# A change to a kernel

A Trainium2 kernel in raw Bass. Each change is traced through the code before it is run; then its result is given, and at the end why.

## The inputs

From the reference program:

~~~python
D_MODEL = 2048
BATCH = 1
SEQ = 256
DEPTH = 1
DEC_BATCH = 8
DEC_SEQ = 8
PAST_LEN = 2048
PAGE_SIZE = 128
D_MIX = 2 * D_MODEL
D_SSM = D_MIX // 2
D_CONV = D_MIX - D_SSM
SSD_HEAD_DIM = 64
SSD_HEADS = D_SSM // SSD_HEAD_DIM
SSD_GROUPS = 4
SSD_REP = SSD_HEADS // SSD_GROUPS
SSD_STATE = 128
SSD_CONV_W = 4
SSD_CHUNK = 128
D_XBC = D_SSM + 2 * SSD_GROUPS * SSD_STATE
CONF_CONV_W = 31
D_FF = 4 * D_MODEL
Z_END = D_SSM
XBC_END = Z_END + D_XBC
DT_END = XBC_END + SSD_HEADS
N_IN = DT_END + 2 * D_CONV
EPS = 1e-6
kernel_name = "hymba_ssd_conformer_sandwich_decoder_step"
_drawn_inputs = setup_inputs
def setup_inputs(seed: int = 0) -> dict:
    key = jax.random.key(seed)
    ks = jax.random.split(key, 24)
    nrm = lambda k, s, sc: jax.random.normal(k, s, jnp.float32) * sc
    dt0 = jnp.exp(jax.random.uniform(ks[8], (DEPTH, SSD_HEADS), jnp.float32) * (math.log(0.1) - math.log(0.001)) + math.log(0.001))
    dt_bias = dt0 + jnp.log(-jnp.expm1(-dt0))
    a_log = jnp.log(jax.random.uniform(ks[9], (DEPTH, SSD_HEADS), jnp.float32, 1.0, 16.0))
    return {
        "x_prompt": nrm(ks[0], (BATCH, SEQ, D_MODEL), 1.0),
        "x_sample": nrm(ks[1], (DEC_BATCH, DEC_SEQ, D_MODEL), 1.0),
        "state_ssm": nrm(ks[2], (DEPTH, DEC_BATCH, SSD_HEADS, SSD_HEAD_DIM, SSD_STATE), 0.3),
        "state_ssd_conv": nrm(ks[3], (DEPTH, DEC_BATCH, SSD_CONV_W - 1, D_XBC), 1.0),
        "state_conformer_conv": nrm(ks[4], (DEPTH, DEC_BATCH, CONF_CONV_W - 1, D_CONV), 0.5),
        "w_in": nrm(ks[5], (DEPTH, D_MODEL, N_IN), D_MODEL ** -0.5),
        "ssd_conv_w": nrm(ks[6], (DEPTH, SSD_CONV_W, D_XBC), SSD_CONV_W ** -0.5),
        "ssd_conv_b": nrm(ks[7], (DEPTH, D_XBC), 0.02),
        "dt_bias": dt_bias,
        "a_log": a_log,
        "d_skip": 1.0 + nrm(ks[10], (DEPTH, SSD_HEADS), 0.1),
        "ssd_norm_w": 1.0 + nrm(ks[11], (DEPTH, D_SSM), 0.05),
        "conf_conv_w": nrm(ks[12], (DEPTH, CONF_CONV_W, D_CONV), CONF_CONV_W ** -0.5),
        "conf_conv_b": nrm(ks[13], (DEPTH, D_CONV), 0.02),
        "conf_norm_w": 1.0 + nrm(ks[14], (DEPTH, D_CONV), 0.05),
        "conf_norm_b": nrm(ks[15], (DEPTH, D_CONV), 0.02),
        "w_out": nrm(ks[16], (DEPTH, D_MIX, D_MODEL), D_MIX ** -0.5),
        "norm_pre_mix": 1.0 + nrm(ks[17], (DEPTH, D_MODEL), 0.05),
        "norm_post_mix": 1.0 + nrm(ks[18], (DEPTH, D_MODEL), 0.05),
        "norm_pre_mlp": 1.0 + nrm(ks[19], (DEPTH, D_MODEL), 0.05),
        "norm_post_mlp": 1.0 + nrm(ks[20], (DEPTH, D_MODEL), 0.05),
        "w_up": nrm(ks[21], (DEPTH, D_MODEL, D_FF), D_MODEL ** -0.5),
        "w_down": nrm(ks[22], (DEPTH, D_FF, D_MODEL), D_FF ** -0.5),
    }
def setup_inputs(seed=0):
    import zlib
    import numpy as np
    out = dict(_drawn_inputs(seed))
    spreads = {}
    factors = {'conf_conv_b': 3.335, 'conf_norm_b': 6.93}
    for name, (base, spread) in spreads.items():
        noise = np.random.default_rng([zlib.crc32(name.encode()), seed]).standard_normal(out[name].shape)
        drawn = base * np.exp(spread * noise) if base else spread * noise
        out[name] = __import__('jax').numpy.asarray(drawn.astype(out[name].dtype))
    for name, factor in factors.items():
        out[name] = (out[name] * factor).astype(out[name].dtype)
    return out
~~~

## The kernel

This version passes the check below. Parts that the changes do not touch are left out, as marked.

~~~python
from contextlib import ExitStack
import numpy as np
import concourse.bass as bass
from concourse import mybir
F32 = mybir.dt.float32
F32R = mybir.dt.float32r
BF16 = mybir.dt.bfloat16
ALU = mybir.AluOpType
ACT = mybir.ActivationFunctionType
ds = bass.ds
P = 128
D = 2048
NT = D // P
SEQ = 256
NB, DS = 8, 8
TOK = SEQ + NB * DS
HEADS, HD, GROUPS, STATE = 32, 64, 4, 128
D_XBC = D + 2 * GROUPS * STATE
NX = D_XBC // P
# ... lines 20 to 24 left out
PEXT = HALO + SEQ
SEXT = HALO + DS
VLEN = PEXT + NB * SEXT
XPEXT = XHALO + SEQ
XSEXT = XHALO + DS
XLEN = XPEXT + NB * XSEXT
VNEW = HALO + NB * DS
XNEW = XHALO + NB * XHALO
# ... lines 33 to 44 left out
class Steps:
    def __init__(self, sem):
        self.sem, self.at, self.made = sem, 0, 0
    def inc(self, ins):
        ins.then_inc(self.sem, 1)
        self.at = self.at + 1
        self.made += 1
        return self.at
# ... lines 53 to 59 left out
def build(nc, x_prompt, x_sample, state_ssm, state_ssd_conv, state_conf, w_in, ssd_conv_w, ssd_conv_b,
# ... lines 61 to 63 left out
    with ExitStack() as ctx:
# ... lines 65 to 87 left out
        xb = place("xb", [P, NX, TOK], at=ar + NT * VLEN)
# ... lines 89 to 92 left out
        sst = place("sst", [NB * XHALO, D_XBC], at=ar + 15360)
# ... lines 94 to 101 left out
        bm = place("bm", [P, NB, P], at=sc + 1024)
        xd = place("xd", [P, 3, P], at=sc + 2048)
        xdd = place("xdd", [P, 3, P], at=sc + 2432)
        h0t = place("h0t", [P, NB, P], at=sc + 2816)
        pst = place("pst", [P, P], at=sc + 3840)
        s0s = place("s0s", [P, P], at=sc + 3968)
# ... lines 108 to 127 left out
        blk = place("blk", [P, NB])
# ... lines 129 to 135 left out
        xs = place("xs", [P, NX, NB * XHALO])
# ... lines 137 to 155 left out
        h0 = place("h0", [P, 2, NB, P], at=sm + 640)
        hout = place("hout", [P, NB, P], at=sm + 2688)
        ecb = place("ecb", [P, 192], at=sm + 3712)
        hts = place("hts", [P, P], at=sm + 3904)
        ysum = place("ysum", [P, TOK], at=sm + 4032)
        gss = place("gss", [P, GROUPS, TOK], at=sm + 4352)
# ... lines 162 to 175 left out
        ps = ctx.enter_context(nc.psum_tensor("ps", [P, 8, 512], F32))
# ... lines 177 to 183 left out
        dve_step, pool_step = sem("dve_step"), sem("pool_step")
# ... lines 185 to 211 left out
        xtile_trans, xd_ready, seg_done, exp_done, mixw_done = (
            sem("xtile_trans"), sem("xd_ready"), sem("seg_done"), sem("exp_done"),
            sem("mixw_done"))
        h0_in = [sem("h0_in0"), sem("h0_in1")]
        h0_trans, h0t_ready, pstart_done, hts_ready = (
            sem("h0_trans"), sem("h0t_ready"), sem("pstart_done"), sem("hts_ready"))
        selt_ready, cb_masked, span_done = sem("selt_ready"), sem("cb_masked"), sem("span_done")
        ecb_mm, ecb_ready, st_done, hnew_done, pst_done, y_done, y_read, g_done = (
            sem("ecb_mm"), sem("ecb_ready"), sem("st_done"), sem("hnew_done"), sem("pst_done"),
# ... lines 221 to 243 left out
        def v_sample(t, n, lo, hi):
            return vx[:, ds(t, n), PEXT:VLEN].rearrange("p n (b j) -> p n b j", b=NB)[:, :, :, lo:hi]
        def v_sample1(t, lo, hi):
            return vx[:, t, PEXT:VLEN].rearrange("p (b j) -> p b j", b=NB)[:, :, lo:hi]
        def seqs(ap):
            return ap.rearrange("p (b j) -> p b j", b=NB)
# ... lines 250 to 257 left out
        def _(sp):
            sp.dma_start(xn[0:NB * DS, 2, :], x_sample.rearrange("b s d -> (b s) d")).then_inc(x_in[2], 16)
# ... lines 260 to 337 left out
        def _(pool):
# ... lines 339 to 349 left out
            v = st.inc(pool.memset(blk[:], 1.0))
# ... lines 351 to 358 left out
            third = seqs(mtri[:, SEQ:TOK])
            v = st.inc(pool.affine_select(out=third, in_=third, compare_op=ALU.is_ge, fill=0.0, base=64,
                                          pattern=[[DS, NB], [1, DS]], channel_multiplier=-1))
            pool.wait_ge(pool_step, v)
            pool.affine_select(out=third, in_=third, compare_op=ALU.is_ge, fill=0.0, base=-64,
                               pattern=[[-DS, NB], [0, DS]], channel_multiplier=1)
            for part in range(3):
                v = st.inc(pool.affine_select(out=sel[:], in_=sel[:], compare_op=ALU.not_equal, fill=1.0,
# ... lines 367 to 369 left out
            v = st.inc(pool.affine_select(out=blk[:], in_=blk[:], compare_op=ALU.is_ge, fill=0.0, base=-64,
                                          pattern=[[-DS, NB]], channel_multiplier=1))
            pool.wait_ge(pool_step, v)
            pool.affine_select(out=blk[:], in_=blk[:], compare_op=ALU.is_ge, fill=0.0, base=64 + DS - 1,
                               pattern=[[DS, NB]], channel_multiplier=-1).then_inc(consts, 1)
# ... lines 375 to 387 left out
            def gather_v(i):
# ... lines 389 to 392 left out
                pool.tensor_copy(vst[:, :, 0:HALO], v_prompt(2 * i, 2, SEQ, PEXT))
# ... lines 394 to 396 left out
            def store_v(i):
                pool.wait_ge(vtok_ready, i + 1)
                pool.dma_start(p_cc[0, 0, :, ds(256 * i, 256)], vtok[0:HALO, :]).then_inc(vout, 16)
                pool.dma_start(s_cc[0, :, HALO - DS:HALO, ds(256 * i, 256)], vtok[HALO:VNEW, :]
                               ).then_inc(vout, 16)
            def sum_tile(j):
# ... lines 403 to 405 left out
                pool.tensor_tensor(msum[:, 0:SEQ], msum[:, 0:SEQ], vx[:, j, 0:SEQ], ALU.add)
                st.inc(pool.tensor_tensor(seqs(msum[:, SEQ:TOK]), seqs(msum[:, SEQ:TOK]),
                                          v_sample1(j, 0, DS), ALU.add))
# ... lines 409 to 434 left out
            pool.dma_start(s_cc[0, :, 0:HALO - DS, :], state_conf[0, :, DS:HALO, :]).then_inc(old_rows, 16)
# ... lines 436 to 490 left out
            def square_tile(i, j):
# ... lines 492 to 494 left out
                if j == 0:
                    st.inc(pool.tensor_tensor(gss[:, i, :], g, g, ALU.mult))
                    return
                v = st.inc(pool.tensor_tensor(sqp[:], g, g, ALU.mult))
                pool.wait_ge(pool_step, v)
                plain()
                st.inc(pool.tensor_tensor(gss[:, i, :], gss[:, i, :], sqp[:], ALU.add))
# ... lines 502 to 515 left out
            v = st.inc(pool.memset(acc2[:], 0.0))
            pool.wait_ge(pool_step, v)
            def square_pair(t0):
                plain()
                v = st.inc(pool.tensor_tensor(sq2[:], mix[:, ds(t0, 2), :], mix[:, ds(t0, 2), :], ALU.mult))
                pool.wait_ge(pool_step, v)
                plain()
                v = st.inc(pool.tensor_tensor(acc2[:], acc2[:], sq2[:], ALU.add))
# ... lines 524 to 529 left out
            pool.tensor_tensor(acc2[:, 0, :], acc2[:, 0, :], acc2[:, 1, :], ALU.add).then_inc(acc_done, 1)
            pool.wait_ge(rms_mm, 2)
            v = st.inc(pool.memset(acc2[:], 0.0))
            pool.wait_ge(pool_step, v)
            for r in range(7):
                pool.wait_ge(read_dve, 32 + r + 1)
                v = st.inc(pool.tensor_tensor(sq2[:], ya[:, 2 * r:2 * r + 2, :], ya[:, 2 * r:2 * r + 2, :],
                                              ALU.mult))
                pool.wait_ge(pool_step, v)
                v = st.inc(pool.tensor_tensor(acc2[:], acc2[:], sq2[:], ALU.add))
                pool.wait_ge(pool_step, v)
            pool.tensor_tensor(acc2[:, 0, :], acc2[:, 0, :], acc2[:, 1, :], ALU.add).then_inc(acc_done, 1)
# ... lines 542 to 545 left out
        def _(act):
# ... lines 547 to 550 left out
            def split(pair, kq, width=256):
# ... lines 552 to 554 left out
                act.activation(whi[:, kq, :, 0:width], raw[:, kq, :, 0:width], ACT.Copy).then_inc(hi_done, 1)
# ... lines 556 to 560 left out
            for r, c in enumerate((2, 0, 1)):
                n = P if c < 2 else NB * DS
# ... lines 563 to 570 left out
                if r == 0:
                    act.wait_ge(pmx_trans, 1)
                    act.activation(pmx[:], ps[:, 4, 480:480 + NT], ACT.Copy).then_inc(pmx_done, 1)
# ... lines 574 to 578 left out
            def first_halves(h):
                if h == 0:
                    act.wait_ge(raw_ready[0], 16)
                act.activation(whi[:, 0, 2 * h:2 * h + 2, :], raw[:, 0, 2 * h:2 * h + 2, :], ACT.Copy
                               ).then_inc(first_hi if h == 0 else hi_done, 1)
            def x_hi(t):
                act.activation(ahi[:, t, :], ps[:, 4 + t % 4, 0:TOK], ACT.Copy, scale=pmx[:, t:t + 1]
                               ).then_inc(ahi_done, 1)
            def x_keep(t):
                act.activation(xt0[:, t, :], ps[:, 4 + t % 4, 0:TOK], ACT.Copy).then_inc(x_copied, 1)
# ... lines 589 to 608 left out
            def conv_states(batch):
                act.wait_ge(xt_stored, 16)
                act.wait_ge(dt_mm, 1)
                for t in range(2 * batch, 2 * batch + 2):
                    act.wait_ge(cst_trans, t + 1)
                    act.activation(v_sample1(t, 0, HALO), ps[:, 7 - 3 * (t % 2), 0:NB * HALO].rearrange(
                        "p (b j) -> p b j", b=NB), ACT.Copy).then_inc(cst_done, 1)
            def xconv_states(h):
                act.wait_ge(sst_trans, h + 1)
                act.activation(xs[:, 12 * h:12 * h + 12, :], ps[:, 5, 0:288].rearrange("p (t r) -> p t r", t=12),
                               ACT.Copy).then_inc(sst_done, 1)
            def dt_part(c):
# ... lines 621 to 633 left out
                if c == 7:
                    act.wait_ge(dt_trans, 1)
                    act.activation(tcol[:], ps[:, 4, 0:288].rearrange("p (c r) -> p c r", c=3), ACT.Copy
# ... lines 637 to 642 left out
            def v_rows(i):
# ... lines 644 to 646 left out
                act.activation(vtok[:], ps[0:VNEW, 5, 0:256], ACT.Copy).then_inc(vtok_ready, 1)
            def conv_begin(j):
# ... lines 649 to 651 left out
                act.activation(vacc()[:, 0:SEQ], vx[:, j, k:k + SEQ], ACT.Identity, scale=w, bias=b)
                act.activation(seqs(vacc()[:, SEQ:TOK]), v_sample1(j, k, k + DS), ACT.Identity, scale=w,
# ... lines 654 to 679 left out
            act.activation(par[:, :, R_CONV:R_CONV + TAPS].rearrange("p t r -> p r t"),
                           ps[:, 5, 0:TAPS * NT].rearrange("p (r t) -> p r t", t=NT), ACT.Copy)
            act.activation(par[:, :, R_VEC:NROW].rearrange("p t r -> p r t"),
                           ps[:, 6, 0:P].rearrange("p (r t) -> p r t", t=NT), ACT.Copy)
            act.activation(sw[:].rearrange("p t r -> p r t"),
                           ps[:, 6, P:P + (XTAPS + 1) * NX].rearrange("p (r t) -> p r t", t=NX), ACT.Copy
                           ).then_inc(par_done, 1)
            act.wait_ge(dt_mm, 1)
            act.activation(dsum[:], ps[:, 4, 0:TOK], ACT.Copy).then_inc(dt_copied, 1)
# ... lines 689 to 692 left out
            def xbc_evac(i, p):
# ... lines 694 to 698 left out
                buf = xe[:, p, :, XPEXT:XLEN].rearrange("p n (b j) -> p n b j", b=NB)
                act.activation(buf[:, :, :, 0:XHALO],
                               xs[:, ds(4 * i + 2 * p, 2), :].rearrange("p n (b j) -> p n b j", b=NB), ACT.Copy)
                act.activation(xe[:, p, :, XHALO:XPEXT], ps[:, 2 * p:2 * p + 2, 0:SEQ], ACT.Copy)
                act.activation(buf[:, :, :, XHALO:XSEXT],
                               ps[:, 2 * p:2 * p + 2, SEQ:TOK].rearrange("p n (b j) -> p n b j", b=NB),
                               ACT.Copy).then_inc(read_act, 1)
# ... lines 706 to 711 left out
            def xbc_silu(i, p):
                act.wait_ge(xconv_done, 2 * i + p + 1)
                for n in range(2):
                    t = 4 * i + 2 * p + n
                    act.activation(xb[:, t, 0:SEQ], xacc(n)[:, 0:SEQ], ACT.Silu)
                    last = act.activation(seqs(xb[:, t, SEQ:TOK]), seqs(xacc(n)[:, XPEXT:XLEN])[:, :, 0:DS],
                                          ACT.Silu)
                last.then_inc(xb_done, 1)
            def x_rows(i):
# ... lines 721 to 723 left out
                act.activation(xtok[:], ps[0:XNEW, 5, :], ACT.Copy).then_inc(xtok_ready, 1)
# ... lines 725 to 762 left out
            def square_group(gg):
                act.wait_ge(cent_done, gg + 1)
                if gg == 3:
                    act.wait_ge(sq_added, 1)
                buf = sqb[gg if gg < 3 else 1]
                act.activation(buf[:, :, 0:SEQ], v_prompt(4 * gg, 4, 0, SEQ), ACT.Square)
                for n in range(4):
                    last = act.activation(seqs(buf[:, n, SEQ:TOK]), v_sample1(4 * gg + n, 0, DS), ACT.Square)
                last.then_inc(sq_ready, 1)
            z(0)
            with act.Fori(1, 3) as i:
                z(i)
            def conf_silu(gg):
                act.wait_ge(cn_done, gg + 1)
                for t in range(4 * gg, 4 * gg + 4):
                    w, b = par[:, t, R_NW:R_NW + 1], par[:, t, R_NB:R_NB + 1]
                    tile = cf[:, t, :]
                    last = act.activation(tile, tile, ACT.Silu, bias=b, scale=w)
                last.then_inc(silu_done, 1)
            act.wait_ge(vout, 2 * 16 * 8)
            act.wait_ge(xout, 2 * 16 * 6)
            for c in range(8):
                ahead(Q_Z, 3, c)
                if c == 2:
                    square_group(0)
                    square_group(1)
                if c == 3:
                    square_group(2)
                    square_group(3)
                    expect_root()
                if c == 5:
                    act.wait_ge(sq_used, 1)
                    root(rb[:], ps[:, 5, 0:TOK])
                if c == 6:
                    z_silu(3, 0)
            conf_silu(0)
            conf_silu(1)
            z_silu(3, 1)
            conf_silu(2)
            def load_h0(T, slot):
                act.dma_start(h0[:, slot], state_ssm[0].rearrange("b (t e) p n -> (e p) t b n", e=2)[:, T]
                              ).then_inc(h0_in[slot], 16)
            def store_h(T):
                act.wait_ge(hnew_done, T + 1)
                act.dma_start(s_ssm[0].rearrange("b (t e) p n -> (e p) t b n", e=2)[:, T], hout[:]
                              ).then_inc(hout_out, 16)
# ... lines 809 to 821 stand in the diff
                act.wait_ge(gn_mm, g + 1)
                act.activation(gss[:, g, :], ps[:, 5, 0:TOK], ACT.Copy).then_inc(gn_kept, 1)
            def gate_root(g):
                act.wait_ge(gn_kept, g + 1)
                act.activation(gss[:, g, :], gss[:, g, :], ACT.Sqrt, bias=eps[:, 0:1], scale=float(GROUPS)
                               ).then_inc(rooted, 1)
            def gate_hi(g):
                act.wait_ge(gn_done, g + 1)
                for t in range(4 * g, 4 * g + 4):
                    act.activation(ghi[:, t, :], zg[:, t, :], ACT.Copy, scale=par[:, t, R_SSD:R_SSD + 1]
                                   ).then_inc(ghi_done, 1)
            def wc(i, final=False):
                for j in range(4):
                    T = 4 * i + j
                    first = isinstance(i, int) and i == 0 and j == 0
                    ahead(Q_WC, i, 2 * j)
                    if j == 0:
                        act.wait_ge(bt_trans, i + 1)
                        act.activation(btok[:], ps[:, 4, 0:384].rearrange("p (c n) -> p c n", c=3), ACT.Copy
                                       ).then_inc(btok_ready, 1)
                    if first:
# ... lines 843 to 849 stand in the diff
                                   ).then_inc(h0t_ready, 1)
                    if not first:
                        act.wait_ge(hnew_done, T)
                    if not (final and j == 3):
                        load_h0(T + 1, (j + 1) % 2)
                    if j == 0 and i >= 2:
                        gate_hi(i - 2)
# ... lines 857 to 869 stand in the diff
                        act.activation(mix[:, ds(4 * i + 2 * p, 2), :], gemm_bank(0), ACT.Copy
                                       ).then_inc(read_act, 1)
                    if j == 1 and i >= 1:
                        gate_root(i - 1)
                    store_h(T)
            act.wait_ge(dt_ready, 1)
            act.wait_ge(xb_done, 12)
            act.wait_ge(msum_done, 1)
            load_h0(0, 0)
            act.wait_ge(cn_done, 4)
            for i in range(3):
                wc(i)
            wc(3, final=True)
            ahead(Q_WS, 0, 0)
            gate_hi(2)
            for c in range(1, 4):
                ahead(Q_WS, 0, c)
            gate_keep(3)
            gate_root(3)
            ahead(Q_WS, 0, 4)
            gate_hi(3)
            for c in range(5, 8):
                ahead(Q_WS, 0, c)
            with act.Fori(1, 4) as i:
                for c in range(8):
                    ahead(Q_WS, i, c)
            expect_root()
            ahead(Q_MLP, 0, 0)
            for n in range(2):
                act.wait_ge(mix_last, n + 1)
                act.activation(sqm[:, n, :], mix[:, NT - 2 + n, :], ACT.Square).then_inc(sqm_done, 1)
            act.wait_ge(rms_mm, 1)
            root(q1[:], ps[:, 4, 0:TOK])
            ahead(Q_MLP, 0, 1)
            def square_x1(g):
                act.activation(sqx[:, 4 * g:4 * g + 4, :], mix[:, 4 * g:4 * g + 4, :], ACT.Square
                               ).then_inc(sqx_done, 1)
            for t in range(NT):
                act.wait_ge(xp_done, t + 1)
                act.activation(ahi[:, t, :], mix[:, t, :], ACT.Copy, scale=par[:, t, R_PREMLP:R_PREMLP + 1]
                               ).then_inc(ahi_done, 1)
                if t % 4 == 3:
                    square_x1(t // 4)
# ... lines 913 to 916 left out
            def hidden(q, i, p):
# ... lines 918 to 921 left out
                act.activation(hhi[:, ds(4 * i + 2 * p, 2), :], hs[:], ACT.Copy).then_inc(hhi_done, 1)
# ... lines 923 to 927 left out
            def scaled(t):
                act.activation(yw[t // 12][:, t % 12, :], ya[:, t, :], ACT.Copy,
                               scale=par[:, t, R_POSTMLP:R_POSTMLP + 1]).then_inc(yw_done, 1)
            def keep_rows(g):
                act.wait_ge(x1_trans, g + 1)
                act.activation(yo[:, 0:2, 512 * g:512 * g + 512], ps[:, 4:6, :], ACT.Copy)
                rows, col = slice(64 * (g % 2), 64 * (g % 2) + 64), 1024 * (g // 2)
                act.activation(yo[rows, 2, col:col + 512], ps[0:64, 6, :], ACT.Copy).then_inc(x1_rows, 1)
# ... lines 936 to 948 left out
            def down(q, i, last=False):
                for c in range(8):
                    if not (last and c >= 6):
                        ahead(q_down(q), i, c)
                    if c % 4 == 3 and isinstance(q, int) and q == 0:
                        p = c // 4
                        act.wait_ge(weights_used, 4 * (q_down(q) + 2 * i + p) + 4)
                        act.activation(ya[:, ds(4 * i + 2 * p, 2), :], gemm_bank(p), ACT.Copy
# ... lines 957 to 988 left out
            for k, (g, c) in enumerate(OUT_BLOCKS):
                if c == 1:
                    act.wait_ge(out_done, k + 1)
                    act.dma_start(y_prompt[0, P:SEQ, 512 * g:512 * g + 512], yo[:, 1, 512 * g:512 * g + 512]
# ... lines 993 to 1001 left out
        def _(dve):
            st = Steps(dve_step)
# ... lines 1004 to 1012 left out
            dve.memset(xn[NB * DS:P, 2, :], 0.0).then_inc(xs_done, 1)
# ... lines 1014 to 1017 left out
            for r, c in enumerate((2, 0, 1)):
                n = P if c < 2 else NB * DS
# ... lines 1020 to 1059 left out
            dve.tensor_tensor(dfold[:], ident[:, 0:2 * HEADS], ident[:, 2 * HEADS:P], ALU.add).then_inc(fold_step, 1)
            dve.wait_ge(fold_step, 1)
            dve.tensor_tensor(dfold[:, 0:HEADS], dfold[:, 0:HEADS], dfold[:, HEADS:2 * HEADS], ALU.add
                              ).then_inc(fold_done, 1)
            def chain(ins):
                dve.wait_ge(dve_step, st.inc(ins))
# ... lines 1066 to 1068 left out
            def dt_part(c):
                if c == 0:
# ... lines 1071 to 1078 left out
                    chain(dve.memset(seqs(hw[:, CUM, SEQ:TOK])[:, :, 0:1], 0.0))
                if c == 1:
                    dve.wait_ge(dt_act, 2)
                    chain(dve.tensor_scalar(row(A), row(E), 2.0, None, ALU.add))
# ... lines 1083 to 1086 left out
                if c == 2:
                    for n in (15, 13, 11, 9, 7, 5, 3):
                        chain(dve.scalar_tensor_tensor(out=row(A), in0=row(A), scalar=1.0 / n, in1=row(S2),
                                                       op0=ALU.add, op1=ALU.mult))
                if c == 3:
                    chain(dve.scalar_tensor_tensor(out=row(A), in0=row(A), scalar=1.0, in1=row(E),
                                                   op0=ALU.add, op1=ALU.mult))
                    chain(dve.scalar_tensor_tensor(out=row(X), in0=row(A), scalar=2.0, in1=row(DTE),
                                                   op0=ALU.mult, op1=ALU.add))
                    chain(dve.tensor_scalar(row(A), row(X), dcol[:, 1:2], -1.0, ALU.mult, ALU.mult))
                    chain(dve.tensor_tensor_scan(out=row(E), data0=row(CUM), data1=row(A), initial=0.0,
                                                 op0=ALU.mult, op1=ALU.add))
# ... lines 1099 to 1103 left out
                    dve.tensor_tensor(seqs(hw[:, DL, SEQ:TOK]),
                                      seqs(hw[:, E, SEQ:TOK])[:, :, DS - 1:DS].to_broadcast([HEADS, NB, DS]),
                                      seqs(hw[:, E, SEQ:TOK]), ALU.subtract).then_inc(dt_dve, 1)
# ... lines 1107 to 1125 left out
            def make_v(i):
                dve.wait_ge(weights_used, 8 if isinstance(i, int) and i == 0 else 4 * (Q_GLU + 2 * i + 1) + 4)
                dve.wait_ge(read_act, i + 1)
                dve.tensor_tensor(v_prompt(2 * i, 2, HALO, PEXT), ps[:, 2:4, 0:SEQ], sg[:, :, 0:SEQ], ALU.mult)
                for n in range(2):
                    last = dve.tensor_tensor(v_sample1(2 * i + n, HALO, SEXT), seqs(ps[:, 2 + n, SEQ:TOK]),
                                             seqs(sg[:, n, SEQ:TOK]), ALU.mult)
# ... lines 1133 to 1136 left out
            def conv(j, c):
# ... lines 1138 to 1141 left out
                acc = (vacc()[:, 0:SEQ], seqs(vacc()[:, SEQ:TOK]))
                for k in range(CUTS[c] - 1, CUTS[c + 1] - 1, -1):
                    src = (vx[:, j, k:k + SEQ], v_sample1(j, k, k + DS))
                    for s in range(2):
                        if k < TAPS - 2:
                            dve.wait_ge(dve_step, part_at[s])
                        ins = dve.scalar_tensor_tensor(
                            out=acc[s] if k else src[s], in0=src[s], scalar=par[:, j, R_CONV + k:R_CONV + k + 1],
                            in1=acc[s], op0=ALU.mult, op1=ALU.add)
                        if k == 0 and s == 1:
                            ins.then_inc(conv_turn, 1)
                        else:
                            part_at[s] = st.inc(ins)
# ... lines 1155 to 1175 left out
            def xconv(i, p):
                dve.wait_ge(xacc_begun, 2 * i + p + 1)
                last_at = [0] * 2
                for k in range(XTAPS - 2, -1, -1):
                    for n in range(2):
                        t = 4 * i + 2 * p + n
                        acc = xacc(n)[:, 0:XLEN - XHALO]
                        if k < XTAPS - 2:
                            dve.wait_ge(dve_step, last_at[n])
                        ins = dve.scalar_tensor_tensor(out=acc, in0=xe[:, p, n, k:k + XLEN - XHALO],
                                                       scalar=sw[:, t, k:k + 1], in1=acc, op0=ALU.mult,
                                                       op1=ALU.add)
                        if k == 0 and n == 1:
                            ins.then_inc(xconv_done, 1)
                        else:
                            last_at[n] = st.inc(ins)
# ... lines 1192 to 1217 left out
            row_p = row[:, 0:SEQ].unsqueeze(1).to_broadcast([P, 4, SEQ])
            row_s = seqs(row[:, SEQ:TOK]).unsqueeze(1).to_broadcast([P, 4, NB, DS])
            def center(gg):
                v = v_prompt(4 * gg, 4, 0, SEQ)
                dve.tensor_tensor(v, v, row_p, ALU.subtract)
                v = v_sample(4 * gg, 4, 0, DS)
                dve.tensor_tensor(v, v, row_s, ALU.subtract).then_inc(cent_done, 1)
            def normalize(gg):
                dve.wait_ge(weights_used, 4 * (Q_WC - 1) + gg + 1)
                out = cf[:, 4 * gg:4 * gg + 4, :]
                dve.tensor_tensor(out[:, :, 0:SEQ], v_prompt(4 * gg, 4, 0, SEQ), row_p, ALU.mult)
                dve.tensor_tensor(out[:, :, SEQ:TOK].rearrange("p n (b j) -> p n b j", b=NB),
                                  v_sample(4 * gg, 4, 0, DS), row_s, ALU.mult).then_inc(cn_done, 1)
# ... lines 1231 to 1243 left out
            for n in range(3):
# ... lines 1245 to 1247 left out
                dve.tensor_tensor(sqb[0][:], sqb[0][:], sqb[n + 1 if n < 2 else 1][:], ALU.add
                                  ).then_inc(sq_added, 1)
            dve.wait_ge(sq_added, 3)
            dve.tensor_tensor(sqb[0][:, 0:2, :], sqb[0][:, 0:2, :], sqb[0][:, 2:4, :], ALU.add).then_inc(sq_added, 1)
# ... lines 1252 to 1277 left out
            def wc(i):
                for j in range(4):
                    T = 4 * i + j
                    first = isinstance(i, int) and i == 0 and j == 0
                    if not first:
                        ahead(Q_WC, i, 2 * j)
                    dve.wait_ge(xtile_trans, T + 1)
                    if not first:
                        dve.wait_ge(y_done, T)
                    dve.tensor_tensor(xd[:].rearrange("p c (h d) -> p c h d", h=2), xt3,
                                      tcol[:, :, ds(HEADS + 2 * T, 2)].unsqueeze(3).to_broadcast([P, 3, 2, HD]),
                                      ALU.mult)
                    dve.tensor_tensor(xdd[:].rearrange("p c (h d) -> p c h d", h=2), xt3,
                                      tcol[:, :, ds(2 * HEADS + 2 * T, 2)].unsqueeze(3).to_broadcast([P, 3, 2, HD]),
                                      ALU.mult).then_inc(xd_ready, 1)
                    cb = ps[:, 2, 0:TOK]
                    if j == 0:
                        dve.wait_ge(cb_done, i + 1)
                        dve.tensor_tensor(cb, cb, mtri[:], ALU.mult).then_inc(cb_masked, 1)
                        dve.wait_ge(cb_masked, i + 1)
                    if first:
                        conf_act(2)
                    dve.wait_ge(exp_done, 2 * T + 1)
                    dve.tensor_tensor(wgt[:, 0, :], cb, wgt[:, 0, :], ALU.mult).then_inc(mixw_done, 1)
                    if j == 0:
                        dve.wait_ge(btok_ready, i + 1)
                        if not first:
                            dve.wait_ge(st_done, 4 * i)
                        dve.tensor_tensor(bm[:], btok[:, 2, :].unsqueeze(1).to_broadcast([P, NB, P]),
                                          blk[:].unsqueeze(2).to_broadcast([P, NB, P]), ALU.mult
                                          ).then_inc(bm_ready, 1)
                    if j == 1 and i >= 2:
                        gate_lo(i - 2)
                    if j == 2 and i >= 1:
                        gate_scale(i - 1)
                    if j == 3 and i >= 1:
                        gate_mult(i - 1)
                    ahead(Q_WC, i, 0 if first else 2 * j + 1)
                    dve.wait_ge(exp_done, 2 * T + 2)
                    dve.tensor_tensor(wgt[:, 1, :], cb, wgt[:, 1, :], ALU.mult).then_inc(mixw_done, 1)
                    if first:
                        conf_act(3)
                        ahead(Q_WC, i, 1)
                    dve.wait_ge(st_done, T + 1)
                    dve.wait_ge(ecb_ready, T + 1)
                    if not first:
                        dve.wait_ge(hout_out, 16 * T)
                        dve.wait_ge(pst_out, 16 * T)
                    v = st.inc(dve.tensor_scalar(s0s[:], ps[:, 4, 0:P], ecb[:, P - 1:P], None, ALU.mult))
                    dve.wait_ge(dve_step, v)
                    dve.tensor_tensor(pst[:], ps[:, 4, P:2 * P], s0s[:], ALU.add).then_inc(pst_done, 1)
                    for b in range(NB):
                        col = P + DS * b + DS - 1
                        last = dve.scalar_tensor_tensor(
                            out=hout[:, b, :], in0=h0[:, j % 2, b, :], scalar=ecb[:, col:col + 1],
                            in1=ps[:, 6 + b // 4, (b % 4) * P:(b % 4 + 1) * P], op0=ALU.mult, op1=ALU.add)
                    last.then_inc(hnew_done, 1)
                    dve.wait_ge(y_done, T + 1)
                    v1 = st.inc(dve.tensor_tensor(yoff[:], ps[:, 5, TOK:512], ecb[:], ALU.mult))
                    v2 = st.inc(dve.scalar_tensor_tensor(
                        out=ysum[:], in0=xb[:, T, :], scalar=par[:, T, R_DSKIP:R_DSKIP + 1],
                        in1=ps[:, 5, 0:TOK], op0=ALU.mult, op1=ALU.add))
                    dve.wait_ge(dve_step, v2)
                    dve.tensor_tensor(ysum[:, P:TOK], ysum[:, P:TOK], yoff[:], ALU.add).then_inc(y_read, 1)
                    dve.wait_ge(y_read, T + 1)
                    dve.tensor_tensor(zg[:, T, :], ysum[:], zg[:, T, :], ALU.mult).then_inc(g_done, 1)
                    dve.wait_ge(g_done, T + 1)
            dve.wait_ge(dt_ready, 1)
            dve.wait_ge(read_act, 28)
            for i in range(4):
                wc(i)
            def first_ws():
                ahead(Q_WS, 0, 0)
                gate_lo(2)
                for c in range(1, 4):
                    ahead(Q_WS, 0, c)
                gate_scale(3)
                gate_mult(3)
                ahead(Q_WS, 0, 4)
                gate_lo(3)
                for c in range(5, 8):
                    ahead(Q_WS, 0, c)
                dve.wait_ge(hout_out, 16 * NT)
                for c in range(3):
                    last = dve.tensor_scalar(diag[:, c, :], ident[:], sx[:, c:c + 1], None, ALU.mult)
                last.then_inc(sdiag_done, 1)
                for p in range(2):
                    dve.wait_ge(weights_used, 4 * Q_WS + 7 + p)
                    m = mix[:, 2 * p:2 * p + 2, :]
                    dve.tensor_tensor(m, gemm_bank(p), m, ALU.add).then_inc(read_dve, 1)
            def scale_x(g):
                x = xr[:, 4 * g:4 * g + 4, :]
                dve.tensor_tensor(x, x, ps[:, 5, 0:TOK].unsqueeze(1).to_broadcast([P, 4, TOK]), ALU.mult
                                  ).then_inc(q1s_done, 1)
            def ws(i, last=False, scale_from=None):
                for c in range(8):
                    ahead(Q_WS, i, c)
                    if scale_from is not None and c in (1, 5):
                        scale_x(scale_from + c // 4)
                    if c % 4 == 3:
                        p = c // 4
                        if not (last and p):
                            dve.wait_ge(weights_used, 4 * (Q_WS + 2 * i + p) + 4)
                        if last and p:
                            for n in range(2):
                                dve.wait_ge(*((mix_tile, 1) if n == 0 else (weights_used, 4 * (Q_WS + 7) + 4)))
                                m = mix[:, NT - 2 + n, :]
                                ins = dve.tensor_tensor(m, ps[:, 2 + n, 0:TOK], m, ALU.add)
                                ins.then_inc(mix_last, 1)
                            dve.sem_inc(read_dve, 1)
                        else:
                            m = mix[:, ds(4 * i + 2 * p, 2), :]
                            dve.tensor_tensor(m, gemm_bank(p), m, ALU.add).then_inc(read_dve, 1)
# ... lines 1391 to 1412 left out
            def x1_sum(t):
                dve.wait_ge(t4_done, t + 1)
                dve.scalar_tensor_tensor(out=mix[:, t, :], in0=mix[:, t, :],
                                         scalar=par[:, t, R_POSTMIX:R_POSTMIX + 1], in1=t4[:, t % 4, :],
                                         op0=ALU.mult, op1=ALU.add).then_inc(xp_done, 1)
# ... lines 1418 to 1430 left out
            for g in range(1, 4):
                dve.wait_ge(sqx_done, g + 1)
                if g > 1:
                    dve.wait_ge(dve_step, v)
                v = st.inc(dve.tensor_tensor(sqx[:, 0:4, :], sqx[:, 0:4, :], sqx[:, 4 * g:4 * g + 4, :], ALU.add))
                if g == 1:
                    ahead(Q_MLP, 0, 6)
            dve.wait_ge(dve_step, v)
# ... lines 1439 to 1441 left out
            v = st.inc(dve.tensor_tensor(qq[:], q1[:], q1[:], ALU.mult))
            dve.wait_ge(dve_step, v)
            dve.wait_ge(rms_mm, 2)
            dve.scalar_tensor_tensor(out=qq[:], in0=qq[:], scalar=EPS, in1=ps[:, 5, 0:TOK], op0=ALU.mult,
                                     op1=ALU.add).then_inc(var2_done, 1)
# ... lines 1447 to 1473 left out
            def down(q, i, last=False):
                for c in range(8):
                    if not (last and c >= 6):
                        ahead(q_down(q), i, c)
                    if c % 4 == 3 and not (isinstance(q, int) and q == 0):
                        p = c // 4
                        if last and p:
                            for n in range(2):
                                dve.wait_ge(tile_used, n + 1)
                                m = ya[:, NT - 2 + n, :]
                                dve.tensor_tensor(m, ps[:, 2 + n, 0:TOK], m, ALU.add).then_inc(last_added, 1)
                                if n == 0:
                                    dve.wait_ge(acc_done, 3)
                                    dve.wait_ge(sqm_done, 3)
                                    dve.tensor_tensor(acc2[:, 0, :], acc2[:, 0, :], sqm[:, 0, :], ALU.add
# ... lines 1489 to 1492 left out
                        dve.tensor_tensor(m, gemm_bank(p), m, ALU.add).then_inc(read_dve, 1)
# ... lines 1494 to 1497 left out
            v = st.inc(dve.reciprocal(q1[:], q1[:]))
            dve.wait_ge(dve_step, v)
# ... lines 1500 to 1516 left out
            for k, (g, c) in enumerate(OUT_BLOCKS):
# ... lines 1518 to 1523 left out
                dve.scalar_tensor_tensor(out=rows_out, in0=ps[:, OUT_BANKS[k % 7], :], scalar=rcol[:, c:c + 1],
                                         in1=rows_out, op0=ALU.mult, op1=ALU.add).then_inc(out_done, 1)
        @block.tensor
        def _(pe):
# ... lines 1528 to 1607 left out
            for k in range(NT):
                own = slice(HEADS * (k % 4), HEADS * (k % 4) + HEADS)
# ... lines 1610 to 1721 left out
            def scan_front(i, j):
                T = 4 * i + j
                first = isinstance(i, int) and i == 0 and j == 0
                if j == 0:
                    if not first:
                        pe.wait_ge(pst_done, T)
                        pe.wait_ge(hts_ready, T)
# ... lines 1729 to 1732 left out
                    for c, off in enumerate((0, P, TOK - P)):
                        last = pe.transpose(ps[:, 4, c * P:(c + 1) * P], xb[:, NT + i, off:off + P], ident[:])
                    last.then_inc(bt_trans, 1)
                    for c, off in enumerate((0, P, TOK - P)):
                        hi = min((c + 1) * P, TOK)
                        last = pe.matmul(ps[:, 2, c * P:hi], xb[:, NT + i, off:off + P], xb[:, NT + GROUPS + i, c * P:hi],
# ... lines 1739 to 1741 left out
                else:
                    pe.wait_ge(pst_done, T)
                for c, off in enumerate((0, P, TOK - P)):
                    last = pe.transpose(ps[:, 4, c * P:(c + 1) * P], xb[:, T, off:off + P], ident[:])
# ... lines 1746 to 1749 left out
                    pe.wait_ge(hnew_done, T)
                for b in range(NB):
                    last = pe.transpose(ps[:, 6 + b // 4, (b % 4) * P:(b % 4 + 1) * P], h0[:, j % 2, b, :],
                                        ident[:])
                last.then_inc(h0_trans, 1)
                if j == 1 and i:
                    gate_mean(i - 1)
            def gate_mean(g):
                pe.wait_ge(gss_done, g + 1)
                pe.wait_ge(y_read, 4 * g + 5 if g < 3 else NT)
                pe.matmul(ps[:, 5, 0:TOK], mean1[:], gss[:, g, :], start=True, stop=True).then_inc(gn_mm, 1)
            def segment(T, e, first):
                if not (first and e == 0):
                    pe.wait_ge(exp_done, 2 * T + e)
                pe.matmul(ps[:, 3, 0:TOK], sel[:, ds(2 * T + e, 1)].to_broadcast([P, P]), cum3[:],
                          start=True, stop=True).then_inc(seg_done, 1)
            def within():
                for c in range(3):
                    lo, hi = c * P, min((c + 1) * P, TOK)
                    for e in range(2):
                        last = pe.matmul(ps[e * HD:(e + 1) * HD, 5, lo:hi], xd[:, c, e * HD:(e + 1) * HD],
                                         wgt[:, e, lo:hi], start=True, stop=True)
                return last
            def scan_back(i, j):
                T = 4 * i + j
                first = isinstance(i, int) and i == 0 and j == 0
                segment(T, 1, first)
                if not first:
                    pe.wait_ge(ecb_ready, T)
                pe.wait_ge(selt_ready, T + 1)
                pe.wait_ge(mixw_done, 2 * T + 1)
                pe.matmul(ps[:, 2, TOK:512], selt[:].rearrange("p h d -> p (h d)"),
                          ecum3[:, P:TOK], start=True, stop=True).then_inc(ecb_mm, 1)
                pe.wait_ge(xd_ready, T + 1)
                pe.wait_ge(btok_ready, i + 1)
                pe.matmul(ps[:, 4, 384:512], btok[:, 0, :], xdd[:, 0, :], start=True, stop=True
                          ).then_inc(pstart_done, 1)
                if not first:
                    pe.wait_ge(y_read, T)
                if j == 1 and i:
                    pe.wait_ge(gn_kept, i)
                pe.wait_ge(h0t_ready, T + 1)
                pe.wait_ge(bm_ready, i + 1)
                for h in range(2):
# ... lines 1794 to 1809 stand in the diff
                first = isinstance(i, int) and i == 0
                for j in range(4):
                    p, kq = j // 2, 2 * (j % 2)
                    if first and j < 2:
                        pe.wait_ge(act_ready, NT + 4 * kq + 4)
                    if kq == 0:
                        pe.wait_ge(read_act, 28 + 2 * i + p if not first or p else 27)
                    granule(Q_WC + 2 * i + p, kq, 0, ahi, alo)
                    scan_front(i, j)
                    if first and j < 2:
                        pe.wait_ge(act_ready, NT + 4 * kq + 8)
                    granule(Q_WC + 2 * i + p, kq + 1, 0, ahi, alo)
                    scan_back(i, j)
            for i in range(4):
                wc(i)
            def piece(s, slot, kq, bank, hi, lo, first=False):
                pe.wait_ge(lo_done[slot], s // 4 + 1)
                for n in range(2):
                    out = ps[:, bank + n, 0:TOK]
                    for k in range(4):
                        kk = 4 * kq + k
                        if first and n == 0:
                            pe.wait_ge(act_ready, 2 * NT + kk + 1)
                        wh, wl = whi[:, slot, k, n * P:(n + 1) * P], wlo[:, slot, k, n * P:(n + 1) * P]
                        pe.matmul(out, wh, hi[:, kk, :], start=(kk == 0), stop=False)
                        pe.matmul(out, wh, lo[:, kk, :], start=False, stop=False)
                        last = pe.matmul(out, wl, hi[:, kk, :], start=False, stop=(kk == NT - 1))
                last.then_inc(weights_used, 1)
            def gemm(pair0, i, hi, lo, counts, operand=None):
                for p in range(2):
                    for s, v in counts(p):
                        pe.wait_ge(s, v)
                    for kq in range(4):
                        if operand and p == 0:
                            pe.wait_ge(operand[0], operand[1] + operand[2] * (kq + 1))
                        granule(pair0 + 2 * i + p, kq, 2 * p, hi, lo)
            for s in range(8):
                p, kq = WS_FIRST[s]
                if s == 0:
                    pe.wait_ge(read_act, 36)
                if s == 2:
                    pe.wait_ge(mixw_done, 2 * NT)
                    pe.wait_ge(ecb_ready, NT)
                if s == 3:
# ... lines 1854 to 1915 left out
            def quarter(q, last_read):
# ... lines 1917 to 1923 left out
            def turn_x1(g):
# ... lines 1925 to 1927 left out
                for n in range(4):
                    t, cols = 4 * g + n, slice(n * P, (n + 1) * P)
                    pe.transpose(ps[:, 4, cols], mix[:, t, 0:P], ident[:])
                    pe.transpose(ps[:, 5, cols], mix[:, t, P:SEQ], ident[:])
                    last = pe.transpose(ps[0:64, 6, cols], mix[:, t, SEQ:TOK], ident[:])
                last.then_inc(x1_trans, 1)
            quarter(1, lambda p: [(read_act, 43 + p)])
            quarter(2, lambda p: [(read_dve, 15 + p)])
            quarter(3, lambda p: [(read_dve, 23 + p)])
# ... lines 1937 to 1955 left out
            def mean_rows(squares, first, stop):
# ... lines 1957 to 1959 left out
                for h in range(2):
                    last = pe.matmul(ps[64 * h:64 * h + 64, COL_BANKS[2], 0:1], squares[:, SEQ:TOK], mean1[:, 0:1],
                                     start=first, stop=stop)
                return last
            def turn_out(k):
# ... lines 1965 to 1967 left out
                for h in range(2 if c == 2 else 1):
                    for n in range(4):
                        t = 4 * (g + h) + n
                        rows, lo = (slice(0, P), c * P) if c < 2 else (slice(64 * h, 64 * h + 64), SEQ)
# ... lines 1972 to 1997 left out
_OUTS = [(1, SEQ, D), (NB, DS, D), (1, 1, HEADS, HD, STATE), (1, 1, XHALO, D_XBC), (1, 1, HALO, D),
         (1, NB, HEADS, HD, STATE), (1, NB, XHALO, D_XBC), (1, NB, HALO, D)]
# ... lines 2000 to 2014 left out
~~~

## The check

Each version is built for the chip and then run in the instruction-level simulator with its race detector on. The run must end, and the outputs must be finite and agree with the reference within bounds. A version can fail by a data race, a semaphore race, a deadlock, NaN or inf, wrong values, a read of memory that it has not written, or a refusal by the build. The simulator fills memory that was never written with NaN and refuses most reads of bytes that still belong to an earlier tile. The race detector takes semaphore waits and drains, with what follows from them, as order. Queue order serves between TensorE's matmuls and transposes, except in the row-tile case below; on another engine it does not order a compute instruction's write after an earlier compute instruction's read, whatever the distance. It also counts as data races, when nothing orders them, two engines on one PSUM bank and 32-partition quadrant, reads included; two matmuls from different row tiles of one tiling mode into one bank and quadrant; and two Pool instructions in which different Q7 cores both read or both write the same 16 partitions, the cores being counted from each operand's start partition. A wait on an engine's compute instruction covers its earlier compute instructions. Most reads of SBUF or PSUM bytes last written under another tensor's name are refused, padding included.

## Change 1, to the kernel above

~~~diff
--- before.py
+++ after.py
@@ -809,13 +809,14 @@
                 act.wait_ge(pst_done, T + 1)
                 act.dma_start(p_ssm[0, 0].rearrange("(t e) p n -> (e p) t n", e=2)[:, T], pst[:]
                               ).then_inc(pst_out, 16)
-            def decay(T, e):
+            def distances(T, e):
                 act.wait_ge(seg_done, 2 * T + e + 1)
                 for c in range(3):
                     lo, hi = c * P, min((c + 1) * P, TOK)
                     last = act.activation(wgt[:, e, lo:hi], ps[:, 3, lo:hi], ACT.Relu, scale=-1.0,
                                           bias=tcol[:, c, ds(2 * T + e, 1)])
                 last.then_inc(span_done, 1)
+            def decays(T, e):
                 act.wait_ge(span_done, 2 * T + e + 1)
                 act.activation(wgt[:, e, :], wgt[:, e, :], ACT.Exp, scale=-1.0).then_inc(exp_done, 1)
             def gate_keep(g):
@@ -843,7 +844,8 @@
                         conf_silu(3)
                     else:
                         act.wait_ge(y_done, T)
-                    decay(T, 0)
+                    distances(T, 0)
+                    decays(T, 0)
                     act.wait_ge(h0_trans, T + 1)
                     act.activation(h0t[:, 0:4, :], ps[:, 6, :].rearrange("p (b n) -> p b n", b=4), ACT.Copy)
                     act.activation(h0t[:, 4:8, :], ps[:, 7, :].rearrange("p (b n) -> p b n", b=4), ACT.Copy
@@ -857,13 +859,14 @@
                     if j == 1 and i >= 1:
                         gate_keep(i - 1)
                     ahead(Q_WC, i, 2 * j + 1)
+                    distances(T, 1)
+                    act.wait_ge(pstart_done, T + 1)
+                    act.activation(hts[:], ps[:, 4, 384:512], ACT.Copy).then_inc(hts_ready, 1)
+                    decays(T, 1)
                     act.wait_ge(ecb_mm, T + 1)
                     if not first:
                         act.wait_ge(y_read, T)
                     act.activation(ecb[:], ps[:, 2, TOK:512], ACT.Copy).then_inc(ecb_ready, 1)
-                    act.wait_ge(pstart_done, T + 1)
-                    act.activation(hts[:], ps[:, 4, 384:512], ACT.Copy).then_inc(hts_ready, 1)
-                    decay(T, 1)
                     if j % 2:
                         p = j // 2
                         act.wait_ge(weights_used, 4 * (Q_WC + 2 * i + p) + 4)
@@ -1794,16 +1797,16 @@
                     own_rows = slice(64 + 32 * h, 96 + 32 * h)
                     pe.matmul(ps[:, 6 + h, :], xdd[own_rows, 2, :], bm[own_rows, 4 * h:4 * h + 4, :],
                               start=True, stop=True)
+                for b in range(NB):
+                    for e in range(4):
+                        quarter = slice(e * P // 4, (e + 1) * P // 4)
+                        pe.matmul(ps[quarter, 5, 448 + DS * b:456 + DS * b], h0t[:, b, quarter],
+                                  xb[:, NT + GROUPS + i, SEQ + DS * b:SEQ + DS * (b + 1)], start=True, stop=True)
                 pe.wait_ge(hts_ready, T + 1)
                 pe.matmul(ps[:, 5, TOK:448], hts[:], xb[:, NT + GROUPS + i, P:SEQ], start=True, stop=True)
                 for c in range(2):
                     last = pe.matmul(ps[:, 4, c * P:(c + 1) * P], xdd[:, c, :], btok[:, c, :], start=True, stop=True)
                 last.then_inc(st_done, 1)
-                for b in range(NB):
-                    for e in range(4):
-                        quarter = slice(e * P // 4, (e + 1) * P // 4)
-                        pe.matmul(ps[quarter, 5, 448 + DS * b:456 + DS * b], h0t[:, b, quarter],
-                                  xb[:, NT + GROUPS + i, SEQ + DS * b:SEQ + DS * (b + 1)], start=True, stop=True)
                 pe.wait_ge(mixw_done, 2 * T + 2)
                 within().then_inc(y_done, 1)
             def wc(i):
~~~

### Trace

1. The hunks.
- Hunk 1: `decay` is split into `distances` (reads bank 3, writes `wgt[:, e]`, increments `span_done`) and `decays` (Exp in place, increments `exp_done`).
- Hunk 2: `decay(T, 0)` becomes the same two parts back to back.
- Hunk 3: the ScalarE order changes from ecb, hts, decay(T,1) to `distances(T, 1)`, hts copy (bank 4), `decays(T, 1)`, ecb copy (bank 2).
- Hunk 4: the 32 matmuls into `ps[quarter, 5, 448..512]`, which read `h0t` and `xb`, move ahead of the `hts_ready` wait and of `st_done`.

2. Counts. There are still two `span_done` and two `exp_done` increments per T, in the order e=0, e=1. T=0 gives 1, 2; T=7 gives 15, 16; T=15 gives 31, 32. These match `2 * T + e + 1`. Hunk 2 emits the identical instruction stream.

3. Is there a cycle? The hts copy needs `pstart_done` T+1.
- TensorE reaches that matmul after `segment(T, 1)` (`exp_done` 2T+1), `ecb_ready` T, `mixw_done` 2T+1, `xd_ready` and `btok_ready`.
- The ScalarE side of these is `decays(T, 0)`, the ecb copy of T-1 and the btok copy, all earlier on its queue.
- TensorE's later waits are `hts_ready` T+1 and `mixw_done` 2T+2. The second needs `exp_done` 2T+2, which comes just after the hts copy.
- The ecb copy waits on `y_read` T, which VectorE gives in trip T-1.
- No wait points forward into a cycle.

4. `wgt[:, 1]` and bank 3 in the earlier `distances(T, 1)`.
- The previous reader of `wgt[:, 1]` is `within()` of T-1, covered by `act.wait_ge(y_done, T)`. That matmul followed `mixw_done` 2T, which covers VectorE's in-place write.
- For T=0 the dropped predecessors were waits on `ecb_mm` and `pstart_done`. `seg_done` 2 still orders after TensorE and `exp_done` 1.
- The next write of bank 3 is `segment(T+1, 0)`, which waits on `exp_done` 2T+2.

5. The hts copy in bank 4.
- The write `pe.matmul(ps[:, 4, 384:512], ...)` follows `xd_ready` T+1, which covers VectorE's `xt3` reads and its `pst` reads of T-1. It also follows `btok_ready`.
- The next bank 4 write follows `pe.wait_ge(hts_ready, T + 1)`, still ahead of the `st_done` matmuls. VectorE's later bank 4 reads of the trip come only after `st_done`.
- The old reader of `hts` is the bank 5 matmul of T-1, earlier on TensorE than the `pstart_done` matmul, so that wait covers it without `y_read`.

6. The ecb copy reads `ps[:, 2, TOK:512]`, columns 320 to 512, on all 128 partitions. VectorE has `cb = ps[:, 2, 0:TOK]` and reads it twice per T, also on all partitions. The Trainium skill, PSUM — Partial Sum Buffer, states that a ScalarE read and a VectorE read in one bank and quadrant collide even on disjoint columns. Both VectorE reads therefore need an order against the copy.

7. First read, `dve.tensor_tensor(wgt[:, 0, :], cb, wgt[:, 0, :], ...)`, raises `mixw_done` to 2T+1. TensorE waits for that before the `ecb_mm` matmul, and the copy waits on `ecb_mm` T+1. This pair is ordered.

8. Second read, `dve.wait_ge(exp_done, 2 * T + 2)` then `dve.tensor_tensor(wgt[:, 1, :], cb, wgt[:, 1, :], ...)`. Previously the Exp that raised `exp_done` to 2T+2 came after the ecb copy, so this wait covered the copy. Now the Exp comes before it. At T=0:
- ScalarE raises `exp_done` to 2 and waits on `ecb_mm` 1. This is already met, since `pstart_done` 1 came later on TensorE. It skips `y_read` and reads bank 2.
- VectorE is released by the same increment and reads bank 2.
- Does ScalarE wait on `mixw_done` 2? Between `decays(T, 1)` and the copy stand only `ecb_mm` T+1 and `y_read` T. These follow `mixw_done` 2T+1 and trip T-1 only.
- Does VectorE wait on the copy? `dve.wait_ge(ecb_ready, T + 1)` stands after the read. The `ahead` call before it is not printed. Its ScalarE counterparts, `ahead(Q_WC, i, 2 * j)` and `2 * j + 1`, precede the copy and cannot cover it.
- T=7 (`exp_done` 16, `ecb_mm` 8, `y_read` 7) and T=15 (32, 16, 15) have the same gap.
- Two engines therefore read bank 2 in all four quadrants with no order between them.

9. The moved matmuls.
- They still follow `y_read` T and `gn_kept` i, which cover the bank 5 readers, and `h0t_ready` T+1.
- Each uses `start=True` and accumulates nothing, so clearing bits costs no data.
- They contract over all 128 rows, in column tiles. The matmuls just before them use 32-row operands but write banks 6 and 7.
- VectorE reads columns 448 to 512 after `y_done`.
- `h0t` is rewritten at T+1 after `y_done` T+1.
- Operands and shapes are unchanged, and no memory is added.

10. Weighing. Steps 2 to 5 and 9 close on printed waits. Step 8 does not: the order between ScalarE's ecb copy and VectorE's second `cb` read is missing on every schedule, from T=0 onward, before any value could go wrong. The forecast is a data race reported as a PSUM bank 2 conflict.

Verdict before the run: it fails with a data race (chance of passing: 4 in 100).

### Result

The version failed with a data race.

~~~text
PsumBankConflict: PSUM bank conflict (core 0): DVE READ(ps) and the earlier Activation READ(ps) both use PSUM bank 2, partitions 0-31, and nothing orders them: the earlier instruction is Activation instruction #442 and engine DVE is only synchronized with Activation instructions through #441.
Prior Instruction I-2444 : ACT Activation wait:S[ecb_mm]>=1 out=[dt.float32@ecb_125_set:[[192, 128], [1, 192]]] in=[dt.float32@ps_set+1344:[[4096, 128], [1, 192]], 0, 1, 0] func=ActivationFunctionType.Copy  update:S[ecb_ready]++1
Current Instruction I-6919 : DVE TensorTensor wait:S[exp_done]>=2 out=[dt.float32@wgt_122_set+320:[[640, 128], [1, 320]]] in=[dt.float32@ps_set+1024:[[4096, 128], [1, 320]], dt.float32@wgt_122_set+320:[[640, 128], [1, 320]]] op=AluOpType.mult  update:S[mixw_done]++1
~~~

## Trying a fix

Step 8 found it at T=0: VectorE's read at `exp_done` 2 meets ScalarE #442, the `ecb_mm` 1 copy; coverage ends at #441, the Exp. The second `cb` read must follow `ecb_ready` T+1; moving that existing wait up supplies this and retains hunk 3's order.

~~~diff
--- before.py
+++ after.py
@@ -1318,4 +1318,5 @@
                     ahead(Q_WC, i, 0 if first else 2 * j + 1)
                     dve.wait_ge(exp_done, 2 * T + 2)
+                    dve.wait_ge(ecb_ready, T + 1)
                     dve.tensor_tensor(wgt[:, 1, :], cb, wgt[:, 1, :], ALU.mult).then_inc(mixw_done, 1)
                     if first:
@@ -1323,5 +1324,4 @@
                         ahead(Q_WC, i, 1)
                     dve.wait_ge(st_done, T + 1)
-                    dve.wait_ge(ecb_ready, T + 1)
                     if not first:
                         dve.wait_ge(hout_out, 16 * T)
~~~

`ecb_ready` T+1 comes from the copy itself, so the second `cb` read now follows it on every T. The copy needs `ecb_mm` T+1 and `y_read` T, neither of which needs `mixw_done` 2T+2, so no cycle forms; the original order already put this copy before that read. Counts and memory stay unchanged. The remaining risk is a fault in the moved bank 5 matmuls that the first one hid, which steps 4, 5 and 9 make unlikely. Chance of passing: 93 in 100.

The patched version passed the check.

The run confirms that ordering VectorE's second `cb` product after `ecb_ready` T+1 is enough in the simulator; the patched version was not run on a chip. The patch cures the fault and keeps all four hunks. It gives up the overlap of that product with the `ecb` copy, and makes `dve.wait_ge(exp_done, 2 * T + 2)` redundant. Placing the `ecb` copy ahead of `decays(T, 1)` would also put the copy before that read. The argument before the run that `ecb_mm` T+1 does not need `mixw_done` 2T+2 rests partly on left-out lines: TensorE also waits on `selt_ready` T+1 there, and what raises it is not printed. The passing run shows no cycle through it.

## Why change 1 failed

The deciding rule comes from the Trainium skill, PSUM — Partial Sum Buffer: two engines on one bank and quadrant collide, reads against reads and disjoint columns included. In the passing kernel `decay(T, 1)` stood after the copy, so VectorE's wait for its Exp covered the copy too. A run on a chip could go wrong: the same page reports status 1004 and mostly wrong data for colliding readers, and the Exp's increment can release VectorE's read just as ScalarE goes on to the copy, which does not wait for that read (not run on a chip).

The trace in hindsight. Step 8 decided it, with step 6 supplying the bank rule. Step 6 is wrong that VectorE reads `cb` twice per T: when `j` is 0, T=0 included, `dve.tensor_tensor(cb, cb, mtri[:], ALU.mult)` also reads and rewrites it. That access comes before the first product on VectorE, so `mixw_done` 2T+1 orders it against the copy and the verdict stands. Step 3's list of TensorE's later waits leaves out `y_read`, `gn_kept`, `h0t_ready` and `bm_ready`, and step 8 says that the `ahead` call is not printed, where only its body is missing. Neither slip changes the verdict.

Step 8 rested partly on left-out lines: the body of VectorE's `ahead` is not printed, and what it waits on was inferred from ScalarE's calls. The result settles that no wait there covers the copy. Step 5 took `xt3` to be a bank 4 view without its definition being printed. The patched version keeps the moved matmuls and the whole of hunk 3's ScalarE order, which supports steps 3, 4, 5 and 9 in the simulator only.

To carry over. When an instruction that carries a semaphore increment moves earlier on its queue, list the instructions it overtakes and check whether a waiter on another engine relied on that increment to cover them. In PSUM, compare by bank and quadrant, and count reads on disjoint columns.
